# A change to a kernel

A Trainium2 kernel in Tile. Each change is traced through the code before it is run; then its result is given, and at the end why.

## The inputs

From the reference program:

~~~python
D_MODEL = 1024
BATCH = 1
SEQ = 1024
DEPTH = 1
CHUNK = 64
D_MIX = D_MODEL
HEAD_DIM = 64
SGU_WIDTH = D_MIX // 4
SGU_HEADS = SGU_WIDTH // HEAD_DIM
SGU_BLOCK = 128
S5_WIDTH = D_MIX // 4
S5_GROUP = 16
S5_N_GROUPS = S5_WIDTH // S5_GROUP
S5_STATE = 64
S5_DT_MIN = 0.001
S5_DT_MAX = 0.1
ATTN_WIDTH = D_MIX // 2
ATTN_HEADS = ATTN_WIDTH // HEAD_DIM
BAND_CHUNKS = 9
BAND = BAND_CHUNKS * CHUNK
MAX_REL = 256
IN_COLS = 2 * SGU_WIDTH + S5_WIDTH + 3 * ATTN_WIDTH
OUT_NORM_GROUP = 64
N_EXPERT_GROUPS = 4
EXPERTS_PER_GROUP = 4
N_EXPERTS = N_EXPERT_GROUPS * EXPERTS_PER_GROUP
TOP_K = 2
D_EXPERT = D_MODEL // 4
EPS = 1e-6
NEG_INF = -1e30
kernel_name = "hybrid_chunk_causal_parallel_heads_hmoe"
~~~

The reference program's inputs, by name, type and shape:

~~~text
x: float32 [1, 1024, 1024]
norm_mix: float32 [1, 1024]
w_in: float32 [1, 1024, 2304]
sgu_norm: float32 [1, 256]
sgu_w: float32 [1, 4, 128, 128]
sgu_b: float32 [1, 4, 128]
s5_lambda_re: float32 [1, 16, 64]
s5_lambda_im: float32 [1, 16, 64]
s5_log_dt: float32 [1, 16]
s5_b_re: float32 [1, 16, 64, 16]
s5_b_im: float32 [1, 16, 64, 16]
s5_c_re: float32 [1, 16, 16, 64]
s5_c_im: float32 [1, 16, 16, 64]
s5_d: float32 [1, 256]
s5_glu_w: float32 [1, 256, 256]
s5_glu_b: float32 [1, 256]
q_norm: float32 [1, 64]
k_norm: float32 [1, 64]
rel_bias: float32 [1, 8, 513]
out_norm: float32 [1, 1024]
w_out: float32 [1, 1024, 1024]
norm_ffn: float32 [1, 1024]
router_group_w: float32 [1, 1024, 4]
router_group_b: float32 [1, 4]
router_expert_w: float32 [1, 4, 1024, 4]
router_expert_b: float32 [1, 4, 4]
w_gate: float32 [1, 16, 1024, 256]
w_up: float32 [1, 16, 1024, 256]
w_down: float32 [1, 16, 256, 1024]
~~~

## The kernel

This version passes the check below. Parts that the changes do not touch are left out, as marked.

~~~python
import concourse.bass as bass
import concourse.tile as tile
from concourse import mybir
F32 = mybir.dt.float32
F32R = mybir.dt.float32r
BF = mybir.dt.bfloat16
I32 = mybir.dt.int32
AF = mybir.ActivationFunctionType
OP = mybir.AluOpType
AX = mybir.AxisListType
PSUM = bass.MemoryType.PSUM
DRAM = bass.MemoryType.DRAM
S = 1024
D = 1024
KD = 8
NT = 8
NH = 8
NG = 16
NE = 16
EPS = 1e-6
BIG = 1e30
MAGIC_I = 1597463007.0
RND = 12582912.0
SLOTS = 32
FARS = 9
FAR = {"z5_0", "z5_1", "kt", "vt", "y", "hg", "w1t", "w1", "cs", "cst", "zz", "f5", "w2", "tp5", "yT", "sg5", "sq5", "gluw", "x2", "h2", "rwd"}
def trunk(tc, A, dbg=None, upto="all"):
    nc = tc.nc
    pe, dve, act, pool, sp = nc.tensor, nc.vector, nc.scalar, nc.gpsimd, nc.sync
    stack = []
    def enter(cm):
        stack.append(cm)
        return cm.__enter__()
    consts = enter(tc.tile_pool(name="consts", bufs=1))
    slots = enter(tc.tile_pool(name="slots", bufs=1))
    raws = enter(tc.tile_pool(name="raws", bufs=4))
    small = enter(tc.tile_pool(name="small", bufs=4))
    work = enter(tc.tile_pool(name="work", bufs=2))
    dram = enter(tc.tile_pool(name="dram", bufs=1, space=DRAM))
    psum_cm = tc.tile_pool(name="psum", bufs=1, space=PSUM)
    psum = enter(psum_cm)
    def const(name, shape, dt=F32):
        return consts.tile(shape, dt, name=name)
    def slot(name, shape, dt=F32):
        return slots.tile(shape, dt, name=name, tag="far" if name in FAR else "slot", bufs=FARS if name in FAR else SLOTS)
    def raw(name, shape):
        return raws.tile(shape, F32, name=name, tag="raw")
    def big(name, shape, dt=F32):
        return psum.tile(shape, dt, name=name, tag="big", bufs=3)
    def acc(name, shape, dt=F32):
        return psum.tile(shape, dt, name=name, tag="acc", bufs=2)
    def bc(ap, shape):
        return ap.to_broadcast(shape)
    def dump(name, view):
        if dbg is not None and name in dbg:
            sp.dma_start(dbg[name], view)
    side = []
    def tick(n=1):
        while n and side:
            try:
                next(side[0])
                n -= 1
            except StopIteration:
                side.pop(0)
    def f32(ap):
        return ap.bitcast(F32)
    def rsqrt(out, ss, n, mean):
        p = out.shape[0]
        h = small.tile([128, 16], F32, name="rq_h", tag="rq_h")
        a = small.tile([128, 16], F32, name="rq_a", tag="rq_a")
        y = small.tile([128, 16], F32, name="rq_y", tag="rq_y")
        h, a, y = h[:p, :n], a[:p, :n], y[:p, :n]
        dve.tensor_scalar(h, ss, mean, EPS, op0=OP.mult, op1=OP.add)
        dve.tensor_scalar(y.bitcast(I32), h.bitcast(I32), -0.5, MAGIC_I, op0=OP.mult, op1=OP.add)
        for it in range(3):
            dve.scalar_tensor_tensor(a, y, -0.5, h, op0=OP.mult, op1=OP.mult)
            dve.tensor_tensor(a, a, y, op=OP.mult)
            dve.scalar_tensor_tensor(out if it == 2 else y, a, 1.5, y, op0=OP.add, op1=OP.mult)
    def split(hi, lo, src, eng_lo=None):
        act.activation(hi, src, AF.Copy)
        (eng_lo or dve).tensor_tensor(lo, src, f32(hi), op=OP.subtract)
    def mm3(out, ah, al, bh, bl, first, last):
        pe.matmul(out, ah, bh, start=first, stop=False)
        pe.matmul(out, ah, bl, start=False, stop=False)
        pe.matmul(out, al, bh, start=False, stop=last)
    x = A["x"].rearrange("b s d -> (b s) d")
    xt = {}
    def load_x(tb):
        t = slot("xt", [128, D])
        sp.dma_start(t, x[tb * 128:(tb + 1) * 128, :])
        return t
    iot = const("iot", [128, 128], I32)
    pool.iota(iot, pattern=[[1, 128]], base=0, channel_multiplier=-1)
    ident = const("ident", [128, 128])
    dve.tensor_scalar(ident, iot, 0.0, None, op0=OP.is_equal)
    def junk():
        return work.tile([128, D], BF, name="junk", tag="w2")
    def bcast_row(name, src, n):
        t = slot(name, [128, n])
        act.dma_start(t, bass.AP(tensor=src.tensor, offset=src.offset, ap=[[0, 128], [1, n]]))
        return t
    gmix = bcast_row("gmix", A["norm_mix"], D)
    hT = [slot(f"hTh{k}", [128, S], F32R) for k in range(KD)]
    lT = [slot(f"hTl{k}", [128, S], F32R) for k in range(KD)]
    w_in = A["w_in"]
    def load_w(c0, n):
        his, los = [], []
        per = 1024 // n
        for r in range(KD // per):
            rw = raw("rw", [128, per, n])
            sp.dma_start(rw, w_in[r * per * 128:(r + 1) * per * 128, c0:c0 + n]
                         .rearrange("(k p) c -> p k c", p=128))
            h = slot("wh", [128, per, n], F32R)
            l = slot("wl", [128, per, n], F32R)
            split(h, l, rw)
            his += [h[:, i] for i in range(per)]
            los += [l[:, i] for i in range(per)]
        return his, los
    def proj(out, sel, w):
        his, los = w
        for k in range(KD):
            mm3(out, hT[k][:, sel], lT[k][:, sel], his[k], los[k], k == 0, k == KD - 1)
    gz = []
    def sgu_proj(tb):
        a = acc("pj", [128, 512])
        proj(a, slice(tb * 128, (tb + 1) * 128), W["sgu"])
        if tb % 2 == 0:
            gz.append(slot("gz", [128, 2, 512]))
        act.activation(gz[tb // 2][:, tb % 2], a, AF.Gelu_apprx_tanh)
    W = {}
    for pr in range(4):
        xs = [load_x(2 * pr), load_x(2 * pr + 1)]
        ss = small.tile([128, 2], F32, name="ssx")
        rs = small.tile([128, 2], F32, name="rsx")
        for q in range(2):
            act.activation(junk(), xs[q], AF.Square, accum_out=ss[:, q:q + 1])
        rsqrt(rs, ss, 2, 1.0 / D)
        xn = []
        for q in range(2):
            t = slot("xn", [128, D])
            dve.scalar_tensor_tensor(t, xs[q], rs[:, q:q + 1], gmix, op0=OP.mult, op1=OP.mult)
            xn.append(t)
        for kq in range(2):
            p = big("hTp", [128, 4, 256])
            for q in range(2):
                for k in range(4):
                    kk = 4 * kq + k
                    pe.transpose(p[:, k, q * 128:(q + 1) * 128], xn[q][:, kk * 128:(kk + 1) * 128], ident)
            for k in range(4):
                kk = 4 * kq + k
                sl = slice(pr * 256, (pr + 1) * 256)
                split(hT[kk][:, sl], lT[kk][:, sl], p[:, k])
        if pr == 0:
            W["sgu"] = load_w(0, 512)
        sgu_proj(2 * pr)
        sgu_proj(2 * pr + 1)
    gsgu = bcast_row("gsgu", A["sgu_norm"], 256)
    sgb = const("sgb", [128, 4])
    act.dma_start(sgb, A["sgu_bT"])
    wsr = slot("wsr", [128, 2, 4, 128])
    act.dma_start(wsr[:, 0], A["sgu_wT"])
    pool.memset(wsr[64:128, 0, :, 0:64], 0.0)
    wsh = slot("wsh", [128, 2, 4, 128], F32R)
    split(wsh[:, 0], wsh[:, 1], wsr[:, 0])
    oa = []
    def sgu():
        for tq in range(2):
            gq_ = gz[2 * tq:2 * tq + 2]
            sv = small.tile([128, 4], F32, name="sv")
            rv = small.tile([128, 4], F32, name="rv")
            vn = slot("vn", [128, 4, 256])
            vh = slot("vh", [128, 4, 256], F32R)
            vl = slot("vl", [128, 4, 256], F32R)
            for t in range(4):
                g = gq_[t // 2][:, t % 2, 256:512]
                dve.tensor_tensor_reduce(out=vn[:, t], in0=g, in1=g, scale=1.0, scalar=0.0, op0=OP.mult, op1=OP.add,
                                         accum_out=sv[:, t:t + 1])
            rsqrt(rv, sv, 4, 1.0 / 256)
            for t in range(4):
                dve.scalar_tensor_tensor(vn[:, t], gq_[t // 2][:, t % 2, 256:512], rv[:, t:t + 1], gsgu,
                                         op0=OP.mult, op1=OP.mult)
            split(vh, vl, vn)
            yield
            p = big("sgup", [128, 4, 4, 64])
            for h in range(4):
                hs = slice(h * 64, (h + 1) * 64)
                mm3(p[:, h], wsh[:, 0, h], wsh[:, 1, h], vh[:, :, hs], vl[:, :, hs], True, True)
            o = slot("oa", [128, 4, 256])
            for h in range(4):
                hs = slice(h * 64, (h + 1) * 64)
                for t in range(2):
                    dve.scalar_tensor_tensor(o[:, 2 * t:2 * t + 2, hs], p[:, h, 2 * t:2 * t + 2], sgb[:, h:h + 1],
                                             gq_[t][:, :, hs], op0=OP.add, op1=OP.mult)
            yield
            if dbg is not None and "o_a" in dbg:
                sp.dma_start(dbg["o_a"].rearrange("(t p) c -> p t c", p=128)[:, 4 * tq:4 * tq + 4], o)
            sq = slot("sqa", [128, 16, 64])
            of = o.rearrange("p t (g c) -> p (t g) c", c=64)
            act.activation(sq, of, AF.Square)
            so = small.tile([128, 16], F32, name="so")
            ro = small.tile([128, 16], F32, name="ro")
            dve.tensor_reduce(so, sq, axis=AX.X, op=OP.add)
            rsqrt(ro, so, 16, 1.0 / 64)
            dve.tensor_tensor(of, of, bc(ro[:, :, None], [128, 16, 64]), op=OP.mult)
            oa.append(o)
            yield
    side.append(sgu())
    W["s5"] = load_w(512, 256)
    z5 = [slot(f"z5_{i}", [128, 8, 8, 16]) for i in range(2)]
    for j in range(8):
        a = acc("pj", [128, 256])
        proj(a, slice(j, S, 8), W["s5"])
        for i in range(2):
            act.activation(z5[i][:, :, 7 - j, :], a[:, i * 128:(i + 1) * 128].rearrange("p (g h) -> p g h", g=8), AF.Copy)
        tick()
    carve = {"t": slot("s5c", [128, 1024]), "o": 0}
    def tmp(shape, p=128):
        n = 1
        for q in shape[1:]:
            n *= q
        o = carve["o"]
        carve["o"] = o + n
        assert o + n <= 1024
        v = carve["t"][0:p, o:o + n]
        if len(shape) == 3:
            v = v.rearrange("p (a b) -> p a b", a=shape[1])
        if len(shape) == 4:
            v = v.rearrange("p (a b c) -> p a b c", a=shape[1], b=shape[2])
        return v
    lam = const("lam", [128, 2, NG])
    act.dma_start(lam, A["lam2"])
    ldt = const("ldt", [128, NG])
    act.dma_start(ldt, bass.AP(tensor=A["log_dt"].tensor, offset=A["log_dt"].offset, ap=[[0, 128], [1, NG]]))
    bc_in = slot("bc_in", [128, 4, NG, 16])
    act.dma_start(bc_in, A["bc2"])
    d5 = const("d5", [16, NG])
    act.dma_start(d5, A["s5_dT"])
    dt = const("dt5", [128, NG])
    act.activation(dt, ldt, AF.Exp)
    th = const("th5", [128, NG])
    dve.tensor_tensor(th, lam[:, 1], dt, op=OP.mult)
    lr = const("lr5", [128, NG])
    dve.tensor_tensor(lr, lam[:, 0], dt, op=OP.mult)
    I2PI_H = 0.159149169921875
    I2PI_L = 0.15915494309189535 - I2PI_H
# ... lines 246 to 264 left out
    SC = 6.283185
    def angles(eng, cs, mul, g0, ng, n, t1, t2):
        sh = [128, ng, n]
        m = bc(mul[:, None, :], sh)
# ... lines 269 to 278 left out
        act.activation(cs, cs, AF.Sin, scale=SC)
# ... lines 280 to 320 left out
    dve.tensor_scalar(nsgn, sgn, -1.0, None, op0=OP.mult)
    bcm = slot("bcm", [128, 4, NG, 16])
    bx, by = bc_in[:, 0], bc_in[:, 1]
    sh = [128, NG, 16]
    kr_b, ki_b = bc(kap[:, 0, :, None], sh), bc(kap[:, 1, :, None], sh)
    kt = tmp([128, NG, 16])
    kis = const("kis", [128, 1, NG])
    dve.tensor_scalar(kis[:, 0], kap[:, 1], sgn, None, op0=OP.mult)
    dve.tensor_tensor(bcm[:, 0], kr_b, bx, op=OP.mult)
    dve.tensor_tensor(kt, bc(kis[:, 0, :, None], sh), by, op=OP.mult)
    dve.tensor_tensor(bcm[:, 0], bcm[:, 0], kt, op=OP.add)
    dve.tensor_tensor(bcm[:, 1], kr_b, by, op=OP.mult)
    dve.tensor_scalar(bcm[:, 1], bcm[:, 1], sgn, None, op0=OP.mult)
    dve.tensor_tensor(kt, ki_b, bx, op=OP.mult)
    dve.tensor_tensor(bcm[:, 1], bcm[:, 1], kt, op=OP.subtract)
    dve.tensor_scalar(bcm[:, 2], bc_in[:, 2], nsgn, None, op0=OP.mult)
    dve.tensor_scalar(bcm[:, 3], bc_in[:, 3], -1.0, None, op0=OP.mult)
    P1, P2, P3, P4 = (bcm[:, i] for i in range(4))
    lagd = dram.tile([NG, 16, 15 * 16], F32, name="lagd")
    carve["t"], carve["o"] = slot("s5d", [128, 1024]), 0
    lags = tmp([128, NG, 16])
    zer = tmp([128, 2, 112])
    dve.memset(zer, 0.0)
    lt = lagd[:]
    sp.dma_start(bass.AP(tensor=lt.tensor, offset=lt.offset, ap=[[480, 128], [240, 2], [1, 112]]), zer)
    dg = tmp([16, NG, 16], 16)
    dve.tensor_tensor(dg, bc(d5[:, :, None], [16, NG, 16]), bc(ident[0:16, None, 0:16], [16, NG, 16]), op=OP.mult)
    glub = const("glub", [128, 256])
    act.dma_start(glub, bass.AP(tensor=A["glu_b"].tensor, offset=A["glu_b"].offset, ap=[[0, 128], [1, 256]]))
    y5 = [slot(f"y5_{i}", [128, 8, 128]) for i in range(2)]
    u5 = [slot(f"u5_{i}", [128, 8, 128]) for i in range(2)]
    def s5():
        for h in range(2):
            p = big("s5u", [128, 8, 128])
            for g in range(8):
                pe.transpose(p[:, g, :], z5[h][:, g].rearrange("p j h -> p (j h)"), ident)
            act.activation(u5[h], p, AF.Copy)
        yield
        sh = [128, 4, 8, 16]
        for b in range(4):
            g0 = 4 * b
            t = slot("w1t", [128, 2, 4, 8, 16])
            dve.tensor_tensor(t[:, 0], bc(akr[:, g0:g0 + 4, 0:8, None], sh), bc(P1[:, g0:g0 + 4, None, :], sh), op=OP.mult)
            pool.tensor_tensor(t[:, 1], bc(aki[:, g0:g0 + 4, 0:8, None], sh), bc(P2[:, g0:g0 + 4, None, :], sh), op=OP.mult)
            dve.tensor_tensor(t[:, 0], t[:, 0], t[:, 1], op=OP.add)
            p = big("s5a", [128, 2, 4, 128])
            for g in range(4):
                wg = t[:, 0, g].rearrange("p k h -> p (k h)")
                pe.matmul(p[:, 0, g, 0:16], wg, P3[:, g0 + g, :], start=True, stop=True)
                pe.transpose(p[:, 1, g, :], wg, ident)
            act.activation(lags[:, g0:g0 + 4, :], p[:, 0, :, 0:16], AF.Copy)
            w = slot("w1", [128, 2, 4, 128])
            act.activation(w[:, 0], p[:, 1], AF.Copy)
            act.activation(w[:, 1, :, 0:64], p[:, 1, :, 64:128], AF.Copy)
            act.activation(w[:, 1, :, 64:128], p[:, 1, :, 0:64], AF.Copy, scale=-1.0)
            dve.tensor_tensor(lags[0:16, g0:g0 + 4], lags[0:16, g0:g0 + 4], dg[:, g0:g0 + 4], op=OP.add)
            for l in range(8):
                sp.dma_start(bass.AP(tensor=lt.tensor, offset=lt.offset + g0 * 3840 + (7 + l) * 16,
                                     ap=[[240, 16], [3840, 4], [1, 16]]), lags[16 * l:16 * l + 16, g0:g0 + 4])
            yield
# ... lines 381 to 400 left out
            for g in range(4):
                dve.tensor_tensor_scan(zz[:, 1, g, :], bc(rad[:, g0 + g:g0 + g + 1], [128, 128]), zz[:, 0, g, :], 0.0,
                                       op0=OP.mult, op1=OP.add)
            f = slot("f5", [128, 2, 4, 128])
            pool.memset(f[:, :, :, 0:1], 0.0)
            for q in range(2):
                (dve if q else pool).tensor_tensor(f[:, q, :, 1:], cs[:, q, :, 0:127], zz[:, 1, :, 0:127], op=OP.mult)
            yield
            w2 = slot("w2", [128, 2, 4, 8, 16])
            ar, ai = bc(akr[:, g0:g0 + 4, 1:9, None], sh), bc(aki[:, g0:g0 + 4, 1:9, None], sh)
            p3, p4 = bc(P3[:, g0:g0 + 4, None, :], sh), bc(P4[:, g0:g0 + 4, None, :], sh)
            dve.tensor_tensor(w2[:, 0], ar, p3, op=OP.mult)
            pool.tensor_tensor(w2[:, 1], ai, p4, op=OP.mult)
            dve.tensor_tensor(w2[:, 0], w2[:, 0], w2[:, 1], op=OP.add)
            dve.tensor_copy(w2[0:64, 1], w2[64:128, 0])
            dve.tensor_scalar(w2[64:128, 1], w2[0:64, 0], -1.0, None, op0=OP.mult)
            tp = slot("tp5", [128, 4, 128])
            for jr in range(8):
                sp.dma_start(tp[16 * jr:16 * jr + 16], bass.AP(tensor=lt.tensor, offset=lt.offset + g0 * 3840 + jr * 16,
                                                               ap=[[240, 16], [3840, 4], [1, 128]]))
            yield
            py = big("s5y", [128, 4, 8, 16])
            for g in range(4):
                o = py[:, g].rearrange("p i h -> p (i h)")
                for q in range(2):
                    pe.matmul(o, f[:, q, g, :], w2[:, q, g].rearrange("p i h -> p (i h)"), start=(q == 0), stop=False)
                pe.matmul(o, u5[b // 2][:, (g0 + g) % 8, :], tp[:, g, :], start=False, stop=True)
            yo = y5[b // 2][:, :, (b % 2) * 64:(b % 2) * 64 + 64].rearrange("p i (g h) -> p g i h", g=4)
            act.activation(yo, py, AF.Gelu_apprx_tanh)
            yield
        gluw = slot("gluw", [128, 2, 256])
        act.dma_start(gluw, A["glu_w"].rearrange("(k p) n -> p k n", p=128))
        for iq in range(2):
            p = big("yTp", [128, 4, 2, 128])
            for i in range(4):
                for h in range(2):
                    pe.transpose(p[:, i, h, :], y5[h][:, 4 * iq + i, :], ident)
            yT = slot("yT", [128, 4, 2, 128])
            act.activation(yT, p, AF.Copy)
            yield
            a = big("glu", [128, 4, 256])
            for i in range(4):
                for h in range(2):
                    pe.matmul(a[:, i, :], yT[:, i, h, :], gluw[:, h, :], start=(h == 0), stop=(h == 1))
            sg = slot("sg5", [128, 4, 256])
            dve.tensor_tensor(sg, a, bc(glub[:, None, :], [128, 4, 256]), op=OP.add)
            act.activation(sg, sg, AF.Sigmoid)
            for h in range(2):
                pool.tensor_tensor(y5[h][:, 4 * iq:4 * iq + 4, :], y5[h][:, 4 * iq:4 * iq + 4, :],
                                   sg[:, :, h * 128:(h + 1) * 128], op=OP.mult)
            yield
        if dbg is not None and "o_b" in dbg:
            for h in range(2):
                sp.dma_start(dbg["o_b"].rearrange("(c i) n -> c i n", i=8)[:, :, h * 128:(h + 1) * 128], y5[h])
        for h in range(2):
            sq = slot("sq5", [128, 8, 2, 64])
            yv = y5[h].rearrange("p i (g c) -> p i g c", g=2)
            act.activation(sq, yv, AF.Square)
            s5s = small.tile([128, 8, 2], F32, name="s5s")
            r5s = small.tile([128, 8, 2], F32, name="r5s")
            dve.tensor_reduce(s5s, sq, axis=AX.X, op=OP.add)
            rsqrt(r5s.rearrange("p a b -> p (a b)"), s5s.rearrange("p a b -> p (a b)"), 16, 1.0 / 64)
            pool.tensor_tensor(yv, yv, bc(r5s[:, :, :, None], [128, 8, 2, 64]), op=OP.mult)
            yield
    side.append(s5())
    def qk_proj(name, w):
        out = []
        for tb in range(NT):
            a = acc("pj", [128, 512])
            proj(a, slice(tb * 128, (tb + 1) * 128), w)
            if tb % 2 == 0:
                out.append(slot(name, [128, 2, 512]))
                s16 = small.tile([128, 2, 8], F32, name="s16")
                r16 = small.tile([128, 2, 8], F32, name="r16")
            act.activation(out[-1][:, tb % 2], a, AF.Copy)
            sq = work.tile([128, 512], F32, name="sqk", tag="w2")
            act.activation(sq, a, AF.Square)
            dve.tensor_reduce(s16[:, tb % 2], sq.rearrange("p (h c) -> p h c", c=64), axis=AX.X, op=OP.add)
            if tb % 2 == 1:
                rsqrt(r16.rearrange("p a b -> p (a b)"), s16.rearrange("p a b -> p (a b)"), 16, 1.0 / 64)
                ov = out[-1].rearrange("p t (h c) -> p t h c", c=64)
                dve.tensor_tensor(ov, ov, bc(r16[:, :, :, None], [128, 2, 8, 64]), op=OP.mult)
            tick(3 if name == "kt" else 1)
        return out
    W["k"] = load_w(1280, 512)
    kt_ = qk_proj("kt", W["k"])
    W["q"] = load_w(768, 512)
    qt_ = qk_proj("qt", W["q"])
    W["v"] = load_w(1792, 512)
    vt = []
    for tb in range(NT):
        a = acc("pj", [128, 512])
        proj(a, slice(tb * 128, (tb + 1) * 128), W["v"])
        if tb % 2 == 0:
            vt.append(slot("vt", [128, 2, 512]))
        act.activation(vt[-1][:, tb % 2], a, AF.Copy)
        tick()
    tick(100)
    gqk = const("gqk", [128, 2])
    act.dma_start(gqk, A["qk2"])
    gq = const("gq", [128, 1])
    dve.tensor_scalar(gq, gqk[:, 0:1], -(64 ** -0.5), None, op0=OP.mult)
    gk = gqk[:, 1:2]
    bd = dram.tile([NH, 128, 767], F32, name="bd")
    bv = bd[:]
    rb = A["relx"]
    sp.dma_start(bv, bass.AP(tensor=rb.tensor, offset=rb.offset, ap=[[767, NH], [0, 128], [1, 767]]))
    nbias = []
    for h in range(NH):
        t = slot("nbias", [128, 640])
        sp.dma_start(t, bass.AP(tensor=bv.tensor, offset=bv.offset + h * 128 * 767 + 127, ap=[[766, 128], [1, 640]]))
        pool.tensor_scalar(t, t, -1.0, None, op0=OP.mult)
        pool.memset(t[0:64, 576:640], BIG)
        pool.memset(t[64:128, 0:64], BIG)
        nbias.append(t)
    kh, kl, q2s, oc = {}, {}, {}, []
    def q_T(i):
        pq = acc("pq", [128, 4, 128])
        for p_ in range(4):
            pe.transpose(pq[:, p_], qt_[i // 2][:, i % 2, p_ * 128:(p_ + 1) * 128], ident)
        q2 = slot("q2", [128, 8, 128], F32R)
        for r in range(2):
            rows, other = slice(64 * r, 64 * r + 64), slice(64 - 64 * r, 128 - 64 * r)
            act.activation(q2[rows, r:8:2], pq[rows], AF.Copy, scale=gq[rows])
            dve.scalar_tensor_tensor(q2[other, r:8:2], pq[rows], gq[rows], f32(q2[rows, r:8:2]),
                                     op0=OP.mult, op1=OP.subtract)
        q2s[i] = q2
    def k_T(i):
        pk = acc("pk", [128, 4, 128])
        for p_ in range(4):
            pe.transpose(pk[:, p_], kt_[i // 2][:, i % 2, p_ * 128:(p_ + 1) * 128], ident)
        kp, ks = i // 2, slice((i % 2) * 128, (i % 2) * 128 + 128)
        if i % 2 == 0:
            for hq in range(2):
                kh[hq, kp] = slot("kh", [128, 4, 256], F32R)
            kl[kp] = slot("kl", [128, 4, 256], F32R)
        for r in range(2):
            rows, other = slice(64 * r, 64 * r + 64), slice(64 - 64 * r, 128 - 64 * r)
            for hq in range(2):
                src = pk[rows, 2 * hq:2 * hq + 2]
# ... lines 541 to 545 left out
    def scores(i, h):
# ... lines 547 to 560 left out
        mn = small.tile([128, 1], F32, name="mn")
# ... lines 562 to 566 left out
    def weighted(i, h, st, ps):
# ... lines 568 to 582 left out
        if h4 == 3:
            oT = work.tile([64, 4, 128], F32, name="ocT", tag="w2")
            act.activation(oT, po, AF.Copy)
            p2 = acc("po2", [128, 4, 64])
            for q in range(4):
                pe.transpose(p2[:, q], oT[:, q], ident[0:64, 0:64])
            rl = small.tile([128, 4], F32, name="rl")
            dve.reciprocal(rl, ols[i][:, 4 * hh:4 * hh + 4])
            dve.tensor_tensor(oc[i // 2][:, i % 2, hh * 256:hh * 256 + 256].rearrange("p (h c) -> p h c", c=64), p2,
                              bc(rl[:, :, None], [128, 4, 64]), op=OP.mult)
    q_T(0)
    k_T(0)
    pend = []
    for i in range(NT):
        if i % 2 == 0:
            oc.append(slot("oc", [128, 2, 512]))
        ols[i] = small.tile([128, 8], F32, name="ol")
        for h in range(NH):
            pend.append((i, h) + scores(i, h))
            if len(pend) > 2:
                weighted(*pend.pop(0))
            if i + 1 < NT and h in (1, 4):
                (q_T if h == 1 else k_T)(i + 1)
    while pend:
        weighted(*pend.pop(0))
    if dbg is not None and "o_c" in dbg:
        for q in range(4):
            sp.dma_start(dbg["o_c"].rearrange("(t p) c -> p t c", p=128)[:, 2 * q:2 * q + 2], oc[q])
    gffn = bcast_row("gffn", A["norm_ffn"], D)
    gout = const("gout", [128, 2, KD])
    act.dma_start(gout, A["gT"])
    wr = slot("wr", [128, KD, 20])
    act.dma_start(wr, A["w_router"].rearrange("(k p) n -> p k n", p=128))
    dve.tensor_tensor(wr, wr, bc(gout[:, 1, :, None], [128, KD, 20]), op=OP.mult)
    br = const("br", [128, 20])
    act.dma_start(br, bass.AP(tensor=A["b_router"].tensor, offset=A["b_router"].offset, ap=[[0, 128], [1, 20]]))
    woh, wol = [], []
    for k in range(KD):
        rw = raw("rwo", [128, D])
        sp.dma_start(rw, A["w_out"][k * 128:(k + 1) * 128, :])
        h = slot("woh", [128, D], F32R)
        l = slot("wol", [128, D], F32R)
        act.activation(h, rw, AF.Copy, scale=gout[:, 0, k:k + 1])
        dve.scalar_tensor_tensor(l, rw, gout[:, 0, k:k + 1], f32(h), op0=OP.mult, op1=OP.subtract)
        woh.append(h)
        wol.append(l)
    oTb = []
    for h in range(2):
        p = big("oTbp", [128, 8, 128])
        for i in range(8):
            pe.transpose(p[:, i, :], y5[h][:, i, :], ident)
        oh = slot(f"oTbh{h}", [128, S], F32R)
        ol = slot(f"oTbl{h}", [128, S], F32R)
        split(oh.rearrange("p (c i) -> p i c", i=8), ol.rearrange("p (c i) -> p i c", i=8), p)
        oTb.append((oh, ol))
    out = A["out"]
    h2d = dram.tile([S, D], F32, name="h2d")
    lg = const("lg", [128, NT, 20])
    def o_pre(tb):
        oct_ = oc[tb // 2][:, tb % 2]
        sq = work.tile([128, 512], F32, name="sqc", tag="w2")
        act.activation(sq, oct_, AF.Square)
        s8 = small.tile([128, 8], F32, name="s8")
        r8 = small.tile([128, 8], F32, name="r8")
        dve.tensor_reduce(s8, sq.rearrange("p (h c) -> p h c", c=64), axis=AX.X, op=OP.add)
        rsqrt(r8, s8, 8, 1.0 / 64)
        ov = oct_.rearrange("p (h c) -> p h c", c=64)
        dve.tensor_tensor(ov, ov, bc(r8[:, :, None], [128, 8, 64]), op=OP.mult)
        p = big("oTp", [128, 6, 128])
        for k in range(6):
            src = oa[tb // 4][:, tb % 4, k * 128:(k + 1) * 128] if k < 2 else oct_[:, (k - 2) * 128:(k - 1) * 128]
            pe.transpose(p[:, k], src, ident)
        oh = slot("oTh", [128, 6, 128], F32R)
# ... lines 656 to 660 left out
        x2 = slot("x2", [128, D])
# ... lines 662 to 674 left out
    def o_post(tb, x2):
# ... lines 676 to 685 left out
        s1 = small.tile([128, 1], F32, name="s1")
        r1 = small.tile([128, 1], F32, name="r1")
        act.activation(junk(), x2, AF.Square, accum_out=s1)
# ... lines 689 to 692 left out
        ls = small.tile([20, 128], F32, name="ls", bufs=2)
# ... lines 694 to 696 left out
        h2 = slot("h2", [128, D])
        dve.scalar_tensor_tensor(h2, x2, r1, gffn, op0=OP.mult, op1=OP.mult)
        sp.dma_start(h2d[tsl, :], h2)
    pre, post = o_pre(0), None
    for tb in range(NT):
        nxt = o_pre(tb + 1) if tb + 1 < NT else None
        x2 = o_mm(tb, *pre)
# ... lines 704 to 708 left out
    def rt(name, shape, dt=F32):
        n = 1
        for q in shape[1:]:
            n *= q
        if dt == F32 and n >= 32 and carve["o"] + n <= 1024:
            return tmp(shape)
        return consts.tile(shape, dt, name=name)
# ... lines 716 to 721 left out
    def first(oh, val, top, m):
        dve.tensor_tensor(oh, val, bc(top[:, :, None], s3), op=OP.is_equal)
        dve.tensor_tensor(oh, oh, w4b, op=OP.mult)
        dve.tensor_reduce(m, oh, axis=AX.X, op=OP.max)
        dve.tensor_tensor(oh, oh, bc(m[:, :, None], s3), op=OP.is_equal)
# ... lines 727 to 752 left out
    w1 = rt("w1r", [128, NT])
    w2 = rt("w2r", [128, NT])
    dve.tensor_tensor(w2, em2, em1, op=OP.subtract)
    act.activation(w2, w2, AF.Exp)
    dve.tensor_scalar(w1, w2, 1.0, None, op0=OP.add)
    dve.reciprocal(w1, w1)
    dve.tensor_tensor(w1, w1, pg, op=OP.mult)
    dve.tensor_tensor(w2, w2, w1, op=OP.mult)
# ... lines 761 to 814 left out
    ps2 = enter(tc.tile_pool(name="ps2", bufs=1, space=PSUM))
    wgu, wd = A["w_gu"], A["w_down"]
    class Expert:
        def __init__(self, e):
            self.e = e
            self.g = {}
            self.d = {}
        def fetch_gu(self, i):
            t = slot("rwg", [128, 2, 512]) if i > 1 else raw("rwg", [128, 2, 512])
            sp.dma_start(t, wgu[self.e].rearrange("(p k) c -> p k c", k=8)[:, 2 * i:2 * i + 2, :])
            self.g[i] = [t]
        def fetch_d(self, r):
            t = slot("rwd", [128, D])
            sp.dma_start(t, wd[self.e, r * 128:(r + 1) * 128, :])
            self.d[r] = [t]
        def hi(self, which, i):
            pc = getattr(self, which)[i]
            h = slot(which + "h", [128, D], F32R)
            act.activation(h, pc[0].rearrange("p k c -> p (k c)") if which == "g" else pc[0], AF.Copy)
            pc.append(h)
        def lo(self, which, i, eng):
            pc = getattr(self, which)[i]
            l = slot(which + "l", [128, D], F32R)
            src = pc[0].rearrange("p k c -> p (k c)") if which == "g" else pc[0]
            eng.tensor_tensor(l, src, f32(pc[1]), op=OP.subtract)
            pc[0] = l
        def gu(self, k, r):
            l, h = self.g[k // 2]
            return [t[:, (k % 2) * 512:(k % 2) * 512 + 512].rearrange("p (m c) -> p m c", m=2)
                    [:, :, r * 128:(r + 1) * 128] for t in (h, l)]
        def dn(self, r, ns):
            l, h = self.d[r]
            return h[:, ns], l[:, ns]
    def places(tiles):
        n_ = len(tiles)
        mp = ps2.tile([128, 2, 5], F32, name="mp")[:, :n_]
# ... lines 851 to 853 left out
        mt = small.tile([128, 2, 6], F32, name="mt", bufs=8)[:, :n_]
        dve.tensor_copy(mt[:, :, 0:5], mp)
        ix = small.tile([128, 2, 1], I32, name="ix", bufs=8)[:, :n_]
# ... lines 857 to 861 left out
    class Tile:
        def __init__(self, ex, rke):
            self.ex, self.rke = ex, rke
            self.hg = self.th = None
        def find(self):
            self.oh = work.tile([128, NT, 128], BF, name="ohs", tag="ohs")
            dve.tensor_tensor(self.oh, bc(sio[:, None, :], [128, NT, 128]), bc(self.rke, [128, NT, 128]), op=OP.is_equal)
        def gather(self):
            self.hg = slot("hg", [128, D])
            pool.indirect_dma_start(out=self.hg, out_offset=None, in_=h2d[:, :],
                                    in_offset=bass.IndirectOffsetOnAxis(ap=self.ix, axis=0))
        def rows(self, q):
            if q == 0:
                self.hp = [None, None]
            self.hp[q] = ps2.tile([128, 4, 128], F32, name=f"hgp{q}")
            for k in range(4):
                pe.transpose(self.hp[q][:, k], self.hg[:, 4 * q + k:D:8], ident)
        def rows_split(self, q):
            if q == 0:
                self.th, self.tl = (slot(n_, [128, KD, 128], F32R) for n_ in ("hgh", "hgl"))
            ks = slice(4 * q, 4 * q + 4)
            split(self.th[:, ks], self.tl[:, ks], self.hp[q])
        def gate_up(self, r, k0=0, k1=KD):
            if k0 == 0:
                self.a = ps2.tile([128, 2, 128], F32, name="gup", bufs=2)
                if r == 0:
                    self.a0 = self.a
            for k in range(k0, k1):
                mm3(self.a, self.th[:, k], self.tl[:, k], *self.ex.gu(k, r), k == 0, k == KD - 1)
        def silu(self, r):
            a = self.a if r else self.a0
            if r == 0:
                self.sg, self.hh = {}, {}
            self.sg[r] = work.tile([128, 2, 128], F32, name="sg", tag="w2")
            act.activation(self.sg[r][:, 0], a[:, 0], AF.Silu)
        def gated(self, r):
            a = self.a if r else self.a0
            dve.scalar_tensor_tensor(self.sg[r][:, 1], a[:, 1], self.gate, self.sg[r][:, 0], op0=OP.mult, op1=OP.mult)
        def hid(self, r):
            if r == 0:
                self.p2 = ps2.tile([128, 2, 128], F32, name="hp")
            pe.transpose(self.p2[:, r], self.sg[r][:, 1], ident)
        def hid_split(self, r):
            self.hh[r] = work.tile([128, 2, 128], F32R, name="hh", tag="hh", bufs=4)
            split(self.hh[r][:, 0], self.hh[r][:, 1], self.p2[:, r])
        def down(self, r, nb):
            if r == 0 and nb == 0:
                self.py = ps2.tile([128, 2, 512], F32, name="yp")
            mm3(self.py[:, nb], self.hh[r][:, 0], self.hh[r][:, 1], *self.ex.dn(r, slice(nb * 512, nb * 512 + 512)),
                r == 0, r == 1)
        def copy(self, nb, eng):
            if nb == 0:
                self.y = slot("y", [128, D])
            o = self.y[:, nb * 512:nb * 512 + 512]
            if eng is act:
                act.activation(o, self.py[:, nb], AF.Copy)
            else:
                eng.tensor_copy(o, self.py[:, nb])
        def put(self):
            pool.indirect_dma_start(out=out[:, :], out_offset=bass.IndirectOffsetOnAxis(ap=self.ix, axis=0),
                                    in_=self.y, in_offset=None, compute_op=OP.add)
# ... lines 923 to 946 left out
    X = [Expert(e) for e in order]
    def ranks(e):
        return rk[:, :, e:e + 1]
    def later(e):
        t = small.tile([128, NT, 1], F32, name="re_", bufs=3)
        dve.tensor_scalar(t, ranks(e), -128.0, None, op0=OP.add)
        return t
# ... lines 954 to 977 left out
    for n, e in enumerate(order):
# ... lines 979 to 1040 left out
        with tc.If(v > 128):
            with tc.manual_schedule(engines=four):
                T1[n].whole()
            with tc.If(v > 256):
                with tc.For_i(256, v, 128):
# ... lines 1046 to 1051 left out
                    more.whole()
    return stack
def layout(inputs):
    import numpy as np
    i = {k: np.asarray(v) for k, v in inputs.items()}
    f = np.ascontiguousarray
    o = {"x": i["x"], "norm_mix": i["norm_mix"][0], "w_in": i["w_in"][0]}
    lr, li = i["s5_lambda_re"][0].T, i["s5_lambda_im"][0].T
    o["lam2"] = np.stack([np.concatenate([lr, lr]), np.concatenate([li, li])], 1)
    br, bi = (i[n][0].transpose(1, 0, 2) for n in ("s5_b_re", "s5_b_im"))
    cr, ci = (i[n][0].transpose(2, 0, 1) for n in ("s5_c_re", "s5_c_im"))
    o["bc2"] = np.stack([np.concatenate(p) for p in ((br, bi), (bi, br), (cr, ci), (ci, cr))], 1)
    o["log_dt"] = i["s5_log_dt"][0]
    o["s5_dT"] = i["s5_d"][0].reshape(16, 16).T
    o["glu_w"] = i["s5_glu_w"][0]
    o["glu_b"] = i["s5_glu_b"][0]
    o["sgu_norm"] = i["sgu_norm"][0]
    o["sgu_bT"] = i["sgu_b"][0].T
    o["sgu_wT"] = i["sgu_w"][0].transpose(2, 0, 1)
    o["qk2"] = np.stack([np.concatenate([i[n][0]] * 2) for n in ("q_norm", "k_norm")], 1)
    o["norm_ffn"] = i["norm_ffn"][0]
    o["gT"] = np.stack([i[n][0].reshape(8, 128).T for n in ("out_norm", "norm_ffn")], 1)
    o["w_out"] = i["w_out"][0]
    o["w_router"] = np.concatenate([i["router_group_w"][0], i["router_expert_w"][0].transpose(1, 0, 2).reshape(D, 16)], 1)
    o["b_router"] = np.concatenate([i["router_group_b"][0], i["router_expert_b"][0].reshape(16)])
    o["w_gu"] = np.concatenate([i["w_gate"][0], i["w_up"][0]], 2)
    o["w_down"] = i["w_down"][0]
    rb = i["rel_bias"][0]
    o["relx"] = np.concatenate([np.repeat(rb[:, 512:], 639 - 255, axis=1), rb[:, 129:512][:, ::-1]], axis=1)
    return {k: f(v) for k, v in o.items()}
def kernel(**inputs):
    import concourse.bacc as bacc
    from concourse.bass_utils import run_bass_kernel_spmd
    nc = bacc.Bacc("TRN2", target_bir_lowering=False, num_devices=1)
    arrays, A = {}, {}
    for name, a in layout(inputs).items():
        arrays[f"in_{name}"] = a
        A[name] = nc.dram_tensor(f"in_{name}", a.shape, mybir.dt.from_np(a.dtype), kind="ExternalInput").ap()
    A["out"] = nc.dram_tensor("out_0", (S, D), F32, kind="ExternalOutput").ap()
# ... lines 1091 to 1093 left out
    r = run_bass_kernel_spmd(nc, [arrays], core_ids=[0])
    return r.results[0]["out_0"].reshape(1, S, D)
~~~

## The check

Each version is built for the chip and then run in the instruction-level simulator with its race detector on. The run must end, and the outputs must be finite and agree with the reference within bounds. A version can fail by a data race, a semaphore race, a deadlock, NaN or inf, wrong values, a read of memory that it has not written, or a refusal by the build. The simulator fills memory that was never written with NaN and refuses most reads of bytes that still belong to an earlier tile. Tile gives a tile its slot at its first write; tiles of one tag take their slots in the order in which the code first writes them, while other ready work may be reordered; a deadlock over slots is found when the kernel is built.

## Change 1, to the kernel above

~~~diff
--- before.py
+++ after.py
@@ -23,7 +23,8 @@
 RND = 12582912.0
 SLOTS = 32
 FARS = 9
-FAR = {"z5_0", "z5_1", "kt", "vt", "y", "hg", "w1t", "w1", "cs", "cst", "zz", "f5", "w2", "tp5", "yT", "sg5", "sq5", "gluw", "x2", "h2", "rwd"}
+FAR = {"xt", "s5c", "bc_in", "bcm", "s5d", "z5_0", "z5_1", "wss", "wsh", "vn", "vh", "vl", "oa", "sqa", "w1t", "w1",
+       "cs", "cst", "zz", "f5", "w2", "tp5", "yT", "sg5", "sq5", "gluw", "oc", "x2", "h2", "hg", "y", "rwd", "nrel"}
 def trunk(tc, A, dbg=None, upto="all"):
     nc = tc.nc
     pe, dve, act, pool, sp = nc.tensor, nc.vector, nc.scalar, nc.gpsimd, nc.sync
@@ -41,8 +42,9 @@
     psum = enter(psum_cm)
     def const(name, shape, dt=F32):
         return consts.tile(shape, dt, name=name)
-    def slot(name, shape, dt=F32):
-        return slots.tile(shape, dt, name=name, tag="far" if name in FAR else "slot", bufs=FARS if name in FAR else SLOTS)
+    def slot(name, shape, dt=F32, far=None):
+        far = name in FAR if far is None else far
+        return slots.tile(shape, dt, name=name, tag="far" if far else "slot", bufs=FARS if far else SLOTS)
     def raw(name, shape):
         return raws.tile(shape, F32, name=name, tag="raw")
     def big(name, shape, dt=F32):
@@ -99,19 +101,21 @@
         t = slot(name, [128, n])
         act.dma_start(t, bass.AP(tensor=src.tensor, offset=src.offset, ap=[[0, 128], [1, n]]))
         return t
-    gmix = bcast_row("gmix", A["norm_mix"], D)
+    gains = const("gains", [128, 3, KD])
+    act.dma_start(gains, A["gT"])
+    gmix, gout, gffn_ = (gains[:, i] for i in range(3))
     hT = [slot(f"hTh{k}", [128, S], F32R) for k in range(KD)]
     lT = [slot(f"hTl{k}", [128, S], F32R) for k in range(KD)]
     w_in = A["w_in"]
-    def load_w(c0, n):
+    def load_w(c0, n, far=0):
         his, los = [], []
         per = 1024 // n
         for r in range(KD // per):
             rw = raw("rw", [128, per, n])
             sp.dma_start(rw, w_in[r * per * 128:(r + 1) * per * 128, c0:c0 + n]
                          .rearrange("(k p) c -> p k c", p=128))
-            h = slot("wh", [128, per, n], F32R)
-            l = slot("wl", [128, per, n], F32R)
+            h = slot("wh", [128, per, n], F32R, far=r < far)
+            l = slot("wl", [128, per, n], F32R, far=r < far)
             split(h, l, rw)
             his += [h[:, i] for i in range(per)]
             los += [l[:, i] for i in range(per)]
@@ -121,47 +125,57 @@
         for k in range(KD):
             mm3(out, hT[k][:, sel], lT[k][:, sel], his[k], los[k], k == 0, k == KD - 1)
     gz = []
+    rs = const("rs", [128, NT])
     def sgu_proj(tb):
         a = acc("pj", [128, 512])
         proj(a, slice(tb * 128, (tb + 1) * 128), W["sgu"])
         if tb % 2 == 0:
             gz.append(slot("gz", [128, 2, 512]))
-        act.activation(gz[tb // 2][:, tb % 2], a, AF.Gelu_apprx_tanh)
+        act.activation(gz[tb // 2][:, tb % 2], a, AF.Gelu_apprx_tanh, scale=rs[:, tb:tb + 1])
     W = {}
+    xs = {0: load_x(0), 1: load_x(1)}
     for pr in range(4):
-        xs = [load_x(2 * pr), load_x(2 * pr + 1)]
-        ss = small.tile([128, 2], F32, name="ssx")
-        rs = small.tile([128, 2], F32, name="rsx")
-        for q in range(2):
-            act.activation(junk(), xs[q], AF.Square, accum_out=ss[:, q:q + 1])
-        rsqrt(rs, ss, 2, 1.0 / D)
-        xn = []
-        for q in range(2):
-            t = slot("xn", [128, D])
-            dve.scalar_tensor_tensor(t, xs[q], rs[:, q:q + 1], gmix, op0=OP.mult, op1=OP.mult)
-            xn.append(t)
         for kq in range(2):
             p = big("hTp", [128, 4, 256])
             for q in range(2):
                 for k in range(4):
                     kk = 4 * kq + k
-                    pe.transpose(p[:, k, q * 128:(q + 1) * 128], xn[q][:, kk * 128:(kk + 1) * 128], ident)
+                    pe.transpose(p[:, k, q * 128:(q + 1) * 128], xs[2 * pr + q][:, kk * 128:(kk + 1) * 128], ident)
             for k in range(4):
                 kk = 4 * kq + k
                 sl = slice(pr * 256, (pr + 1) * 256)
-                split(hT[kk][:, sl], lT[kk][:, sl], p[:, k])
+                act.activation(hT[kk][:, sl], p[:, k], AF.Copy, scale=gmix[:, kk:kk + 1])
+                dve.scalar_tensor_tensor(lT[kk][:, sl], p[:, k], gmix[:, kk:kk + 1], f32(hT[kk][:, sl]),
+                                         op0=OP.mult, op1=OP.subtract)
         if pr == 0:
             W["sgu"] = load_w(0, 512)
+            for tb in range(2, NT):
+                xs[tb] = load_x(tb)
+        ss = small.tile([128, 2], F32, name="ssx")
+        for q in range(2):
+            act.activation(junk(), xs[2 * pr + q], AF.Square, accum_out=ss[:, q:q + 1])
+        rsqrt(rs[:, 2 * pr:2 * pr + 2], ss, 2, 1.0 / D)
         sgu_proj(2 * pr)
         sgu_proj(2 * pr + 1)
-    gsgu = bcast_row("gsgu", A["sgu_norm"], 256)
+    W["s5"] = load_w(512, 256)
+    W["k"] = load_w(1280, 512)
+    rd = dram.tile([NT, 128], F32, name="rd")
+    rsp = acc("rsp", [NT, 128])
+    pe.transpose(rsp, rs, ident)
+    rst = const("rst", [NT, 128])
+    dve.tensor_copy(rst, rsp)
+    act.dma_start(rd, rst)
+    r8 = const("r8", [128, 8])
+    act.dma_start(r8, rd[:].rearrange("t (a j) -> (t a) j", j=8))
+    wss = slot("wss", [128, 1024])
+    gsgu, wsr = wss[:, 512:768], wss[:, 0:512].rearrange("p (h c) -> p h c", h=4)
+    act.dma_start(gsgu, bass.AP(tensor=A["sgu_norm"].tensor, offset=A["sgu_norm"].offset, ap=[[0, 128], [1, 256]]))
     sgb = const("sgb", [128, 4])
     act.dma_start(sgb, A["sgu_bT"])
-    wsr = slot("wsr", [128, 2, 4, 128])
-    act.dma_start(wsr[:, 0], A["sgu_wT"])
-    pool.memset(wsr[64:128, 0, :, 0:64], 0.0)
+    act.dma_start(wsr, A["sgu_wT"])
+    pool.memset(wsr[64:128, :, 0:64], 0.0)
     wsh = slot("wsh", [128, 2, 4, 128], F32R)
-    split(wsh[:, 0], wsh[:, 1], wsr[:, 0])
+    split(wsh[:, 0], wsh[:, 1], wsr)
     oa = []
     def sgu():
         for tq in range(2):
@@ -204,15 +218,6 @@
             dve.tensor_tensor(of, of, bc(ro[:, :, None], [128, 16, 64]), op=OP.mult)
             oa.append(o)
             yield
-    side.append(sgu())
-    W["s5"] = load_w(512, 256)
-    z5 = [slot(f"z5_{i}", [128, 8, 8, 16]) for i in range(2)]
-    for j in range(8):
-        a = acc("pj", [128, 256])
-        proj(a, slice(j, S, 8), W["s5"])
-        for i in range(2):
-            act.activation(z5[i][:, :, 7 - j, :], a[:, i * 128:(i + 1) * 128].rearrange("p (g h) -> p g h", g=8), AF.Copy)
-        tick()
     carve = {"t": slot("s5c", [128, 1024]), "o": 0}
     def tmp(shape, p=128):
         n = 1
@@ -347,6 +352,15 @@
     dve.tensor_tensor(dg, bc(d5[:, :, None], [16, NG, 16]), bc(ident[0:16, None, 0:16], [16, NG, 16]), op=OP.mult)
     glub = const("glub", [128, 256])
     act.dma_start(glub, bass.AP(tensor=A["glu_b"].tensor, offset=A["glu_b"].offset, ap=[[0, 128], [1, 256]]))
+    side.append(sgu())
+    z5 = [slot(f"z5_{i}", [128, 8, 8, 16]) for i in range(2)]
+    for j in range(8):
+        a = acc("pj", [128, 256])
+        proj(a, slice(j, S, 8), W["s5"])
+        for i in range(2):
+            act.activation(z5[i][:, :, 7 - j, :], a[:, i * 128:(i + 1) * 128].rearrange("p (g h) -> p g h", g=8),
+                           AF.Copy, scale=r8[:, j:j + 1])
+        tick()
     y5 = [slot(f"y5_{i}", [128, 8, 128]) for i in range(2)]
     u5 = [slot(f"u5_{i}", [128, 8, 128]) for i in range(2)]
     def s5():
@@ -463,6 +477,11 @@
             pool.tensor_tensor(yv, yv, bc(r5s[:, :, :, None], [128, 8, 2, 64]), op=OP.mult)
             yield
     side.append(s5())
+    nrel = slot("nrel", [NH, 767])
+    act.dma_start(nrel, A["relx"])
+    dve.tensor_scalar(nrel, nrel, -1.0, None, op0=OP.mult)
+    bd = dram.tile([NH, 128, 767], F32, name="bd")
+    bv = bd[:]
     def qk_proj(name, w):
         out = []
         for tb in range(NT):
@@ -472,28 +491,29 @@
                 out.append(slot(name, [128, 2, 512]))
                 s16 = small.tile([128, 2, 8], F32, name="s16")
                 r16 = small.tile([128, 2, 8], F32, name="r16")
-            act.activation(out[-1][:, tb % 2], a, AF.Copy)
+            act.activation(out[-1][:, tb % 2], a, AF.Copy, scale=rs[:, tb:tb + 1])
             sq = work.tile([128, 512], F32, name="sqk", tag="w2")
-            act.activation(sq, a, AF.Square)
+            act.activation(sq, a, AF.Square, scale=rs[:, tb:tb + 1])
             dve.tensor_reduce(s16[:, tb % 2], sq.rearrange("p (h c) -> p h c", c=64), axis=AX.X, op=OP.add)
             if tb % 2 == 1:
                 rsqrt(r16.rearrange("p a b -> p (a b)"), s16.rearrange("p a b -> p (a b)"), 16, 1.0 / 64)
                 ov = out[-1].rearrange("p t (h c) -> p t h c", c=64)
                 dve.tensor_tensor(ov, ov, bc(r16[:, :, :, None], [128, 2, 8, 64]), op=OP.mult)
-            tick(3 if name == "kt" else 1)
+            tick(4 if name == "kt" else 1)
         return out
-    W["k"] = load_w(1280, 512)
     kt_ = qk_proj("kt", W["k"])
-    W["q"] = load_w(768, 512)
+    for h in range(NH):
+        sp.dma_start(bd[h:h + 1], bc(nrel[h:h + 1, None, :], [1, 128, 767]))
+    W["q"] = load_w(768, 512, 2)
     qt_ = qk_proj("qt", W["q"])
-    W["v"] = load_w(1792, 512)
+    W["v"] = load_w(1792, 512, 1)
     vt = []
     for tb in range(NT):
         a = acc("pj", [128, 512])
         proj(a, slice(tb * 128, (tb + 1) * 128), W["v"])
         if tb % 2 == 0:
-            vt.append(slot("vt", [128, 2, 512]))
-        act.activation(vt[-1][:, tb % 2], a, AF.Copy)
+            vt.append(slot("vt", [128, 2, 512], far=tb > 3))
+        act.activation(vt[-1][:, tb % 2], a, AF.Copy, scale=rs[:, tb:tb + 1])
         tick()
     tick(100)
     gqk = const("gqk", [128, 2])
@@ -501,15 +521,10 @@
     gq = const("gq", [128, 1])
     dve.tensor_scalar(gq, gqk[:, 0:1], -(64 ** -0.5), None, op0=OP.mult)
     gk = gqk[:, 1:2]
-    bd = dram.tile([NH, 128, 767], F32, name="bd")
-    bv = bd[:]
-    rb = A["relx"]
-    sp.dma_start(bv, bass.AP(tensor=rb.tensor, offset=rb.offset, ap=[[767, NH], [0, 128], [1, 767]]))
     nbias = []
     for h in range(NH):
         t = slot("nbias", [128, 640])
         sp.dma_start(t, bass.AP(tensor=bv.tensor, offset=bv.offset + h * 128 * 767 + 127, ap=[[766, 128], [1, 640]]))
-        pool.tensor_scalar(t, t, -1.0, None, op0=OP.mult)
         pool.memset(t[0:64, 576:640], BIG)
         pool.memset(t[64:128, 0:64], BIG)
         nbias.append(t)
@@ -609,11 +624,9 @@
         for q in range(4):
             sp.dma_start(dbg["o_c"].rearrange("(t p) c -> p t c", p=128)[:, 2 * q:2 * q + 2], oc[q])
     gffn = bcast_row("gffn", A["norm_ffn"], D)
-    gout = const("gout", [128, 2, KD])
-    act.dma_start(gout, A["gT"])
     wr = slot("wr", [128, KD, 20])
     act.dma_start(wr, A["w_router"].rearrange("(k p) n -> p k n", p=128))
-    dve.tensor_tensor(wr, wr, bc(gout[:, 1, :, None], [128, KD, 20]), op=OP.mult)
+    dve.tensor_tensor(wr, wr, bc(gffn_[:, :, None], [128, KD, 20]), op=OP.mult)
     br = const("br", [128, 20])
     act.dma_start(br, bass.AP(tensor=A["b_router"].tensor, offset=A["b_router"].offset, ap=[[0, 128], [1, 20]]))
     woh, wol = [], []
@@ -622,8 +635,8 @@
         sp.dma_start(rw, A["w_out"][k * 128:(k + 1) * 128, :])
         h = slot("woh", [128, D], F32R)
         l = slot("wol", [128, D], F32R)
-        act.activation(h, rw, AF.Copy, scale=gout[:, 0, k:k + 1])
-        dve.scalar_tensor_tensor(l, rw, gout[:, 0, k:k + 1], f32(h), op0=OP.mult, op1=OP.subtract)
+        act.activation(h, rw, AF.Copy, scale=gout[:, k:k + 1])
+        dve.scalar_tensor_tensor(l, rw, gout[:, k:k + 1], f32(h), op0=OP.mult, op1=OP.subtract)
         woh.append(h)
         wol.append(l)
     oTb = []
@@ -1055,7 +1068,7 @@
     import numpy as np
     i = {k: np.asarray(v) for k, v in inputs.items()}
     f = np.ascontiguousarray
-    o = {"x": i["x"], "norm_mix": i["norm_mix"][0], "w_in": i["w_in"][0]}
+    o = {"x": i["x"], "w_in": i["w_in"][0]}
     lr, li = i["s5_lambda_re"][0].T, i["s5_lambda_im"][0].T
     o["lam2"] = np.stack([np.concatenate([lr, lr]), np.concatenate([li, li])], 1)
     br, bi = (i[n][0].transpose(1, 0, 2) for n in ("s5_b_re", "s5_b_im"))
@@ -1070,7 +1083,7 @@
     o["sgu_wT"] = i["sgu_w"][0].transpose(2, 0, 1)
     o["qk2"] = np.stack([np.concatenate([i[n][0]] * 2) for n in ("q_norm", "k_norm")], 1)
     o["norm_ffn"] = i["norm_ffn"][0]
-    o["gT"] = np.stack([i[n][0].reshape(8, 128).T for n in ("out_norm", "norm_ffn")], 1)
+    o["gT"] = np.stack([i[n][0].reshape(8, 128).T for n in ("norm_mix", "out_norm", "norm_ffn")], 1)
     o["w_out"] = i["w_out"][0]
     o["w_router"] = np.concatenate([i["router_group_w"][0], i["router_expert_w"][0].transpose(1, 0, 2).reshape(D, 16)], 1)
     o["b_router"] = np.concatenate([i["router_group_b"][0], i["router_expert_b"][0].reshape(16)])
~~~

### Trace

1. The diff, hunk by hunk.
 - `FAR` changes: `kt` and `vt` leave; `xt`, `s5c`, `bc_in`, `bcm`, `s5d`, `wss`, `wsh`, `vn`, `vh`, `vl`, `oa`, `sqa`, `oc` and `nrel` enter. `SLOTS = 32` and `FARS = 9` stay.
 - `slot` gains `far=None`, which overrides the name lookup.
 - `gmix` becomes a column of const `gains`, with `gout` and `gffn_`; `gT` in `layout` gets three rows.
 - `load_w` gains `far`: rounds `r < far` go to tag "far".
 - The x phase transposes raw x, scales by `gmix` when splitting, and keeps the row factor in const `rs`.
 - `W["s5"]` and `W["k"]` load earlier; `rs` is transposed to PSUM `rsp`, goes to DRAM `rd` and returns as `r8`.
 - `wss` holds `gsgu` and `wsr`; the z5 loop moves after the S5 constants and scales by `r8`.
 - `nrel` is negated once and written to `bd` by eight DMAs; the per-tile negation of `nbias` goes.
 - `qk_proj` scales by `rs` and ticks 4 for kt; `W["q"]` has far 2, `W["v"]` has far 1, and `vt` is far when `tb > 3`.

2. Gains. `np.stack([... ("norm_mix", "out_norm", "norm_ffn")], 1)` gives [128, 3, 8]. `gmix, gout, gffn_` are rows 0, 1, 2 in that order, each [128, 8]. `gmix[:, kk:kk+1]` is the factor of feature kk*128+p, and after the transpose p is the feature's partition. The DMA into `gains` writes every byte before the first read. The indices agree.

3. Is moving the row factor past the projection exact in meaning? h = x·rs·g, and the projection is linear, so scaling the output row by rs gives the same. The Gelu takes `scale=rs[:, tb:tb + 1]`; the Trainium skill's ScalarE page states `func(scale * in + bias)` with a per-partition scale, so the factor enters before the Gelu. The Square in `qk_proj` carries the same scale. Token rows are the partitions of `a`. Values hold.

4. Does `r8` line up? `rs` is [128, 8]; its transpose is [8, 128] with entry (t, p) for token 128t+p. `rd` viewed `t (a j) -> (t a) j` puts token 128t+8a+j on partition 16t+a, column j. The z5 projection `slice(j, S, 8)` puts token 8c+j on partition c. First trip j=0, c=0: token 0. Last trip j=7, c=127: token 1023. Both match. `rst` is a VectorE copy out of PSUM, and the DMAs touch SBUF and DRAM only.

5. Tag "slot", start. hT and lT take 16. `W["sgu"]` has per = 2 and 4 rounds: 8, giving 24. gz takes 4, giving 28. `W["s5"]` has per = 4 and 2 rounds: 4, giving 32. `W["k"]` needs 8 more; the sgu weights are last read by `sgu_proj(7)`, earlier in the code, and need nothing from `W["k"]`. That wait ends.

6. Tag "far", start. Eight xt and `wss` make 9; `wsh` waits for an xt, whose readers (transposes and Square) come earlier. In sgu's second trip the live ones are `wss`, `wsh`, `bcm`, `s5d`, two z5, the first `oa`, `vn`, `vh`: 9, with `vl` a tenth. Does it stall? `gsgu` is last read by `vn[:, 3]`, so `wss` falls free before `split(vh, vl, vn)`. This closes if `s5c` is dead by then; its readers among lines 246 to 320 are left out and not guessed at.

7. Tag "slot" through k and q. At the k phase: hT/lT 16, `W["k"]` 8, y5 2, u5 2, kt 4: 32. kt now counts here, since `kt` has left `FAR`. At the q phase `load_w(768, 512, 2)` puts rounds 0 and 1 in far and rounds 2 and 3 in slot, 4 tiles. With u5 still live: 16 + 4 + 2 + 2 + 4 kt + 4 qt = 32. It fits exactly.

8. Tag "slot" at the v phase. `load_w(1792, 512, 1)` has far only for r = 0, so rounds 1, 2, 3 take 3 × 2 = 6 slot tiles. Standing tiles: hT/lT 16, y5 2, kt 4, qt 4 = 26, taking u5 and the q weights as already released. 26 + 6 = 32. Then at tb = 0 `vt.append(slot("vt", [128, 2, 512], far=tb > 3))` has far False, so vt[0] is the 33rd, and vt[1] at tb = 2 the 34th. Only vt[2] and vt[3] go to far. Can any of the 32 be released before vt[0] is written?

9. Each holder in turn.
 - kt and qt: read by `k_T(i)` and `q_T(i)`, whose `kt_[i // 2]` and `qt_[i // 2]` first appear after the v loop. Those write `q2` and `kh`, slot tiles themselves, which queue behind vt in first-write order.
 - y5: read by the `oTbp` transposes after attention.
 - hT, lT and the six weights: `proj` reads all eight k at every tb, so none is free before the matmuls of tb = 7.

10. Can the matmuls of tb = 7 run first? `a = acc("pj", [128, 512])` shares tag "acc" with `bufs=2`. The only reader of `a` is `act.activation(vt[-1][:, tb % 2], a, AF.Copy, ...)`. For tb = 0 and tb = 1 that target is vt[0], which has no slot. Both acc buffers stay held, so tb = 2 has no PSUM tile and tb = 7 is never reached. vt[0] waits for a slot, the slots wait for tb = 7, tb = 7 waits for acc, and acc waits for vt[0]: a closed cycle.

11. Is the count itself sound against the version before? There kt and vt were far, and the v phase held 16 + y5 2 + qt 4 + weights 8 + oa 2 = 32 in slot, which fits if `s5d` is released by then. The same count after the change gives 16 + 2 + 4 + 4 + 6 + 2 vt = 34: kt +4 and vt +2, against oa −2 and weights −2. The disagreement of two is real. Even with only vt[0] counted it is 33 against 32.

12. Remaining places, briefly. `nrel` is written by DMA and negated before the `bd` DMAs, and `nbias` reads `bd` after them; memsets with BIG follow each load. Far at attention: oa 2, vt 2, oc 4 fit in 9, with `s5d` exactly 9. No other fault shows in printed lines.

13. Weighing: the slot cycle at the first `vt` write holds on every schedule, since each release it needs lies behind it through the held acc buffers and the first-write order of the tags. The build's slot assignment should meet it before anything runs. The expected result is a deadlock found at build time.

Verdict before the run: it deadlocks (chance of passing: 4 in 100).

### Result

The version deadlocked.

~~~text
DeadlockException: Deadlock detected!
Tile vt_2222 (needed by I-2223, InstActivation from kernel.py::516) is waiting for a slot of tag 'slot' of pool 'slots' (bufs=32); all of that tag's slots are held by hTh0_81, hTh1_82, hTh2_83, hTh3_84, hTh4_85, hTh5_86, hTh6_87, hTh7_88, hTl0_89, hTl1_90, hTl2_91, hTl3_92, hTl4_93, hTl5_94, hTl6_95, hTl7_96, kt_1110, kt_1325, kt_1534, kt_1732, qt_1894, qt_1970, qt_2046, qt_2122, wh_2181, wh_2187, wh_2193, wl_2182, wl_2188, wl_2194, y5_0_1077, y5_1_1078.
Tile rwo_4108 (needed by I-4109, InstDMACopy from kernel.py::635) is waiting for a slot of tag 'raw' of pool 'raws' (bufs=4); all of that tag's slots are held by rwo_4084, rwo_4090, rwo_4096, rwo_4102.
Tile pj_2250 (needed by I-2251, InstMatmult from kernel.py::85) is waiting for a slot of tag 'acc' of pool 'psum' (bufs=2); all of that tag's slots are held by pj_2197, pj_2224.
If the tiles on a line above must be live at the same time, raise bufs= for their tag or give some of them another tag.
  line 1104, in kernel: with tile.TileContext(nc) as tc:
~~~

## Trying a fix

Steps 8 to 10 found it. The message lists their 32 holders: hT and lT 16, kt 4, qt 4, y5 2, wh 3, wl 3. vt_2222 is the 33rd, and pj_2250 waits for acc. A repair must free two "slot" places; sending the second weight round to "far" does.

~~~diff
--- before.py
+++ after.py
@@ -507,5 +507,5 @@
     W["q"] = load_w(768, 512, 2)
     qt_ = qk_proj("qt", W["q"])
-    W["v"] = load_w(1792, 512, 1)
+    W["v"] = load_w(1792, 512, 2)
     vt = []
     for tb in range(NT):
~~~

"slot" now holds 26 standing tiles, 4 weights and vt[0], vt[1]: exactly 32. "far" holds oa 2, v weights 4, vt 2 and at most s5d: 9 of 9. Round 1 may wait for the far q weights, whose readers come earlier. SBUF size does not grow. The risk is a far tile still live through left-out lines, or a far shortage in the output phase, where xt, x2 and h2 share places beside oa and oc. Chance of passing: 66 in 100.

The patched version passed the check.

The pass confirms that four "slot" weights leave room for both early `vt` tiles and that "far" suffices, the output phase included; it does not show how full "far" gets. The patch cures the fault; it was not run on a chip. It gives up two "far" places during the v phase. "A repair must free two "slot" places": raising `SLOTS` to 34 would also supply them, if SBUF has room. That "far" count guesses at left-out lines, where `s5c` may be read. Sending all of `vt` to "far" is another candidate.

## Why change 1 failed

The rule is printed with the check: a tile takes its slot at its first write, and tiles of one tag are first written in code order. When every place of a tag is held, the next tile is therefore served only if some holder's last access can run without it.

In the passing kernel above, `kt` and `vt` both stood in `FAR`, so no `vt` write competed with the standing tiles of "slot". `rwo_4108` waits further on, likely because the `woh`/`wol` slots come behind the same queue.

On a chip. The build stops while the instructions are being ordered, so no program exists and nothing reaches a chip.

The trace in hindsight. The forecast before the first run was right, and by the real cause: steps 8 to 10 decided it.

Step 6 left `s5c` open on left-out lines, step 9 leaned on the partly left-out `k_T`, and step 11 assumed `s5d` released in the earlier version. The message confirms step 8's assumption that `u5` and the q weights are gone from "slot". It names no wait on tag "far", so step 6's question played no part in this failure, and the patched version, which puts two more weight tiles there, still found room.

To carry over. When a change moves tiles between tags of fixed `bufs`, recount each tag at every first write of one of its tiles while the moved tiles are live. Where the count exceeds `bufs`, check whether enough holders can be released without an instruction that itself waits for the tile in need, through a small PSUM tag included.
